# A change to a kernel

A Trainium2 kernel in raw Bass. Each change is traced through the code before it is run; then its result is given, and at the end why.

## The inputs

From the reference program:

~~~python
D_MODEL = 1024
BATCH = 1
SEQ = 512
DEPTH = 2
HEAD_DIM = 64
GROUP_HEADS = 4
GROUP_WIDTH = GROUP_HEADS * HEAD_DIM
N_GROUPS = 4
D_MIX = N_GROUPS * GROUP_WIDTH
NSA_HEADS = GROUP_HEADS
GDN_HEADS = GROUP_HEADS
MLSTM_HEADS = GROUP_HEADS
CMP_STRIDE = 16
CMP_BLOCK = 2 * CMP_STRIDE
CMP_HIDDEN = 256
SLC_BLOCK = 64
N_SLC = 16
N_LOCAL_SLC = 2
WINDOW = 512
Q_BLOCK = 128
FORCE = 1e6
N_BUCKETS = 32
MAX_DISTANCE = 128
SC_WIDTH = 3
GDN_CONV = 4
GDN_CHUNK = 64
MLSTM_CHUNK = 64
D_FF = 2816
N_SUBLAYERS = 3
EPS = 1e-6
D_IN = sum(s for _, s in IN_LAYOUT)
D_MIX_2 = D_MODEL
D_SGU = D_MIX_2 // 2
SGU_GROUPS = 4
SGU_GROUP_DIM = D_SGU // SGU_GROUPS
CHUNK = 128
D_ATTN = D_MIX_2 - D_SGU
N_HEADS = 4
HEAD_DIM_2 = D_ATTN // N_HEADS // 2
V_HEAD_DIM = 2 * HEAD_DIM_2
ROT_DIM = HEAD_DIM_2 // 4
ROPE_THETA = 500000.0
CONV_WIDTH = 3
D_IN_2 = 2 * D_SGU + 3 * D_ATTN
_first_inputs = second_inputs
_narrow_inputs = second_inputs
_drawn_inputs = setup_inputs
def setup_inputs(seed=0):
    out = dict(first_inputs(seed))
    for name, value in second_inputs(seed + 1).items():
        if name != "x":
            out[name + "_2"] = value
    return out
def setup_inputs(seed=0):
    import zlib
    import numpy as np
    out = dict(_drawn_inputs(seed))
    spreads = {}
    factors = {'q_norm_g': 8.0,
     'k_norm_g': 8.0,
     'gdn_norm_g': 8.0,
     'mlstm_norm_g': 8.0,
     'mix_norm_g': 2.828,
     'lambda_q1_2': 4.917,
     'lambda_k1_2': 3.483}
    for name, (base, spread) in spreads.items():
        noise = np.random.default_rng([zlib.crc32(name.encode()), seed]).standard_normal(out[name].shape)
        drawn = base * np.exp(spread * noise) if base else spread * noise
        out[name] = jnp.asarray(drawn.astype(out[name].dtype))
    for name, factor in factors.items():
        out[name] = (out[name] * factor).astype(out[name].dtype)
    return out
~~~

## The kernel

This version passes the check below. Parts that the changes do not touch are left out, as marked.

~~~python
from contextlib import ExitStack
import numpy as np
import concourse.bass as bass
from concourse import mybir
F32 = mybir.dt.float32
F32R = mybir.dt.float32r
I32 = mybir.dt.int32
ALU = mybir.AluOpType
ACT = mybir.ActivationFunctionType
AX = mybir.AxisListType
P = 128
T = 512
TT = T // P
D = 1024
KT = D // P
# ... lines 16 to 28 left out
ADA_DN1 = 5
# ... lines 30 to 32 left out
ADA_DN2 = 28
# ... lines 34 to 36 left out
U_IN = U_DN1 + 2 * KT
N_IN = 30
C_UNITS = 8
N_MIX = N_IN + C_UNITS
U_OUT = U_IN + N_MIX
# ... lines 42 to 84 left out
PA_Q, PA_KS, PA_KW, PA_KC, PA_VC, PA_VSW, PS, PB_B, PB_C, PB_X = 0, 2, 3, 4, 5, 6, 7, 8, 10, 12
PC_Q, PC_K, PC_V, PC_Z, PD_Q, PD_K, PD_V, PD_O = 14, 16, 18, 20, 22, 24, 26, 28
R_I, R_F, R_AL, R_BE = 32, 64, 68, 96
K_BE, K_GC, K_A, K_M, NCOL = 12, 16, 20, 24, 28
H = 4
HD = 64
NB = 32
NCB = 31
MASKED = -1e30
Y_EARLY = (PA_Q, PA_Q + 1, PB_B, PB_B + 1, PD_O, PD_O + 1)
Y_HIGH = (PA_VSW, PS, PB_X, PB_X + 1, PC_V, PC_V + 1)
NE = len(Y_EARLY)
K_EARLY = (0, 1, 2, 3, 6, 7)
K_LATE = (4, 5)
A_BANK = (4, 6)
TURN_BANK = (0, 1, 4, 5)
KQ_BANK = (6, 7, 2, 3)
PARTS = {"turned": (0, 6), "first_state": (6, 12), "u1": (12, 15), "s1": (15, 18), "u2": (18, 21), "s2": (21, 24),
         "u3": (24, 30), "last": (30, 42), "normed": (42, 48)}
HEAD_NORMS = ((PA_Q, 1.0, 1), (PA_Q + 1, 1.0, 1), (PA_KS, 1.0 / HD, 0), (PA_KW, 1.0 / HD, 0),
              (PC_K, 1.0, 0), (PC_K + 1, 1.0, 0), (PC_Q, 64.0, 1), (PC_Q + 1, 64.0, 1))
NORM_BANK = (4, 4, 4, 4, 0, 1, 6, 7)
SCALE_BANK = (2, 3, 4, 7)
ORDER = (PS, PD_V, PD_V + 1, PD_K, PD_Q, PD_K + 1, PD_Q + 1, PA_KC, PA_VC, PD_O, PD_O + 1,
         PA_Q, PA_Q + 1, PA_KS, PA_KW, PA_VSW, PC_K, PC_K + 1, PC_V, PC_V + 1, PC_Q, PC_Q + 1,
# ... lines 110 to 129 left out
    at = {}
# ... lines 131 to 199 left out
    at = {}
# ... lines 201 to 231 left out
X_ID, X_ONE, X_BO, X_CM, X_CMT, X_SA, X_CS, X_SG, X_EPS = 0, P, 2 * P, 3 * P, 4 * P, 5 * P, 5 * P + 4, 5 * P + 32, 5 * P + 33
# ... lines 233 to 241 left out
HALVES = (slice(0, W2), slice(W2, T))
# ... lines 243 to 246 left out
FIRST_COUNTS = {"w_in0": 704, "w_in1": 704, "w_hi": 88, "w_lo": 88, "w_used": 88, "sil": 4, "g_mul": 4, "g_hi": 44,
    "g_lo": 44, "x_new": 24, "x_mid": 16, "ada_in0": 480, "ada_in1": 480, "ada_in2": 96, "ada_in3": 96, "ada_sum": 72,
    "ada_done": 36, "mod_set": 10, "pool": 31, "sumsq": 3, "ms": 6, "ln": 19, "rstd": 6, "last_sq": 6, "hf": 48,
    "h_hi": 48, "h_lo": 48, "mixc_in0": 16, "mixc_in1": 16, "mixc_in2": 16, "mixc_in3": 16, "pm": 30, "cv": 24,
    "conv_silu": 6, "g_sig": 2, "sm_v": 9, "sm_a": 5, "ar_ps": 1, "colp": 1, "b_pool": 6, "b_cv": 6, "b_ss": 1,
    "b_rs": 1, "n_sq": 8, "n_ss": 8, "n_rs": 8, "n_out": 10, "d_nmp": 4, "d_nm": 4, "d_vt": 2, "d_vd": 2,
    "d_one": 1, "d_s": 16, "d_wd": 16, "d_wt": 28, "d_nd": 4, "d_post": 16, "d_sv": 16, "o_sq": 3, "o_v": 12,
    "o_rs": 3, "o_t": 6, "c_kt": 2, "c_v1": 16, "c_vt": 2, "c_a": 24, "c_bp": 2, "c_gp": 2, "c_grp": 4,
    "c_v2": 20, "c_kk": 4, "c_kq": 4, "c_qd": 3, "c_xt": 4, "c_nk": 24, "c_z": 24, "c_zc": 24, "c_xz": 20,
    "c_xu": 20, "c_zp": 24, "c_pu": 24, "c_u": 2, "c_uc": 2, "c_w": 2, "c_wc": 2, "c_wp": 3, "c_vn": 8,
    "c_o": 4, "c_od": 4, "c_sp": 3, "c_st": 12, "a_x2": 10, "a_x2h": 2, "a_x2l": 2, "a_v": 15,
    "a_v6": 1, "a_yc": 4, "a_exp": 4, "a_cmp": 9, "a_cv": 8,
    "a_s": 32, "a_l": 32, "a_nm": 8, "a_e": 32, "a_t": 32,
    "a_tc": 32, "a_pv": 32, "a_yv": 20, "y_hi": 8, "y_lo": 8, "x_half": 3, "half_ps": 3, "x_part": 8, "c_zero": 4, "o_used": 6, "sq0": 7,
    "r_in0": 352, "r_in1": 288, "q_sum": 80, "q_hi": 140, "q_lo": 140,
    "q_p": 200, "q_c": 20, "q_v": 160, "q_s": 60, "t_s": 8, "t_hi": 8, "t_lo": 8, "t_d": 2}
SECOND_COUNTS = {"w_in0": 704, "w_in1": 704, "w_hi": 88, "w_lo": 88, "w_used": 88, "sil": 22, "g_mul": 22, "g_hi": 22,
    "g_lo": 22, "x_new": 16, "ada_in0": 16, "ada_in1": 16, "mod_set": 1, "pool": 26, "sumsq": 2, "ms": 4,
    "ln": 12, "rstd": 4, "last_sq": 4, "hf": 32, "h_hi": 32, "h_lo": 32, "pm": 20, "conv_silu": 8, "b_pool": 1,
    "b_cv": 3, "b_ss": 1, "b_rs": 1, "n_sq": 4, "n_ss": 4, "n_rs": 4, "n_out": 4, "d_vt": 4, "d_vd": 4,
    "o_sq": 4, "o_v": 12, "o_rs": 4, "o_t": 4, "c_kt": 8, "c_v1": 8, "c_vt": 4, "c_a": 4, "c_v2": 8, "c_qd": 8,
    "c_z": 44, "c_xu": 88, "c_u": 4, "c_uc": 4, "c_w": 4, "a_v": 32, "a_cv": 16, "a_s": 32, "a_l": 32,
    "a_nm": 16, "a_e": 32, "a_t": 16, "a_tc": 16, "a_pv": 16, "a_yv": 16, "y_hi": 8, "y_lo": 8, "x_half": 2, "half_ps": 2}
ADA_START = {"ada_in0": 16, "ada_in1": 16, "ada_in2": 16, "ada_in3": 16}
def later(i):
    return not isinstance(i, int) or i > 0
# ... lines 273 to 323 left out
    return 11 + 2 * k
def n_c_kd(k):
# ... lines 326 to 337 stand in the diff
    return 3 + k
def n_a_hd(k):
# ... lines 340 to 396 left out
def build(nc, a, out):
    ctx = ExitStack()
    with ctx:
# ... lines 400 to 408 left out
        TB = 4 * T
# ... lines 410 to 457 left out
        pm = place("pm", [P, 2 * FT, T], at=o_g)
# ... lines 459 to 461 left out
        o_sq = o_misc - 4 * TB - 3 * TB
# ... lines 463 to 502 left out
        HR = pmv("HR", 33.90625, [P, TT, H])
# ... lines 504 to 516 left out
        YH = [pmv(f"YH{i}", t, [P, T], F32R) for i, t in enumerate(Y_HIGH)]
        YL = [pmv(f"YL{i}", t, [P, T], F32R) for i, t in enumerate(Y_EARLY)]
# ... lines 519 to 525 left out
        NN = [htv(f"NN{h}", 4 + h, [P, TT, P]) for h in range(H)]
# ... lines 527 to 529 left out
        TMP = [pmv(f"TMP{i}", 40 + i, [P, TT, P]) for i in range(2)]
        NK = TMP
# ... lines 532 to 536 left out
        EGP = [pmv(f"EGP{i}", PA_KC + i, [P, T]) for i in range(2)]
# ... lines 538 to 564 left out
        YQ = pmv("YQ", PD_Q, [P, TT, H * HD])
# ... lines 566 to 596 left out
        ident = cst[:, X_ID:X_ID + P]
# ... lines 598 to 605 left out
        bank = [ctx.enter_context(nc.psum_tensor(f"bank{i}", [P, 512], F32)) for i in range(8)]
# ... lines 607 to 610 left out
        def bc(ap, shape):
            return ap.broadcast_to(shape)
        S = Names()
# ... lines 614 to 621 left out
        S.const_in = sem("const_in", False)
        S.x_in = sem("x_in", False)
        S.x_turned = sem("x_turned", False)
        S.x_copied = sem("x_copied", False)
        S.tab_in = sem("tab_in", False)
        S.tab_set = sem("tab_set", False)
        S.bias_ps = sem("bias_ps", False)
        S.bias_sb = sem("bias_sb", False)
        S.bias_out = sem("bias_out", False)
        S.skew_in = sem("skew_in", False)
        S.bm_ps = sem("bm_ps", False)
        S.bm_set = sem("bm_set", False)
        S.cb_set = sem("cb_set", False)
        S.fin = sem("fin", False)
        S.stored = sem("stored", False)
        S.pos_in = sem("pos_in", False)
        S.trig_v = sem("trig_v", False)
        S.trig_a = sem("trig_a", False)
        S.flat = sem("flat", False)
        S.cond = sem("cond", False)
        S.sq0 = sem("sq0")
        S.sq0_used = sem("sq0_used", False)
        S.ada0_done = sem("ada0_done", False)
        S.w_in0 = sem("w_in0")
        S.w_in1 = sem("w_in1")
        S.w_hi = sem("w_hi")
        S.w_lo = sem("w_lo")
        S.w_used = sem("w_used")
        S.sil = sem("sil")
        S.g_mul = sem("g_mul")
        S.g_hi = sem("g_hi")
        S.g_lo = sem("g_lo")
        S.x_new = sem("x_new")
        S.x_mid = sem("x_mid")
        S.x_part = sem("x_part")
        S.r_in0 = sem("r_in0")
        S.r_in1 = sem("r_in1")
        S.r_in = [S.r_in0, S.r_in1]
        S.q_sum = sem("q_sum")
        S.q_hi = sem("q_hi")
        S.q_lo = sem("q_lo")
        S.q_p = sem("q_p")
        S.q_c = sem("q_c")
        S.q_v = sem("q_v")
        S.q_s = sem("q_s")
        S.t_s = sem("t_s")
        S.t_hi = sem("t_hi")
        S.t_lo = sem("t_lo")
        S.t_d = sem("t_d")
        S.c_zero = sem("c_zero")
        S.o_used = sem("o_used")
        S.x_half = sem("x_half")
        S.par_in = sem("par_in", False)
        S.ada_in0 = sem("ada_in0")
        S.ada_in1 = sem("ada_in1")
        S.ada_in2 = sem("ada_in2")
        S.ada_in3 = sem("ada_in3")
        S.ada_sum = sem("ada_sum")
        S.ada_done = sem("ada_done")
        S.mod_set = sem("mod_set")
        S.pool = sem("pool")
        S.sumsq = sem("sumsq")
        S.ms = sem("ms")
        S.ln = sem("ln")
        S.rstd = sem("rstd")
        S.last_sq = sem("last_sq")
        S.half_ps = sem("half_ps")
        S.hf = sem("hf")
        S.h_hi = sem("h_hi")
        S.h_lo = sem("h_lo")
        S.mixc_in0 = sem("mixc_in0")
        S.mixc_in1 = sem("mixc_in1")
        S.mixc_in2 = sem("mixc_in2")
        S.mixc_in3 = sem("mixc_in3")
        S.pm = sem("pm")
        S.cv = sem("cv")
        S.conv_silu = sem("conv_silu")
        S.g_sig = sem("g_sig")
        S.sm_v = sem("sm_v")
        S.sm_a = sem("sm_a")
        S.ar_ps = sem("ar_ps")
        S.colp = sem("colp")
        S.b_pool = sem("b_pool")
        S.b_cv = sem("b_cv")
        S.b_ss = sem("b_ss")
        S.b_rs = sem("b_rs")
        S.n_sq = sem("n_sq")
        S.n_ss = sem("n_ss")
        S.n_rs = sem("n_rs")
        S.n_out = sem("n_out")
        S.d_nmp = sem("d_nmp")
        S.d_nm = sem("d_nm")
        S.d_vt = sem("d_vt")
        S.d_vd = sem("d_vd")
        S.d_one = sem("d_one")
        S.d_s = sem("d_s")
        S.d_wd = sem("d_wd")
        S.d_wt = sem("d_wt")
        S.d_nd = sem("d_nd")
        S.d_post = sem("d_post")
        S.d_sv = sem("d_sv")
        S.o_sq = sem("o_sq")
        S.o_v = sem("o_v")
        S.o_rs = sem("o_rs")
        S.o_t = sem("o_t")
        S.c_kt = sem("c_kt")
        S.c_v1 = sem("c_v1")
        S.c_vt = sem("c_vt")
        S.c_a = sem("c_a")
        S.c_bp = sem("c_bp")
        S.c_gp = sem("c_gp")
        S.c_grp = sem("c_grp")
        S.c_v2 = sem("c_v2")
        S.c_kk = sem("c_kk")
        S.c_kq = sem("c_kq")
        S.c_qd = sem("c_qd")
        S.c_xt = sem("c_xt")
        S.c_nk = sem("c_nk")
        S.c_z = sem("c_z")
        S.c_zc = sem("c_zc")
        S.c_xz = sem("c_xz")
        S.c_xu = sem("c_xu")
        S.c_zp = sem("c_zp")
        S.c_pu = sem("c_pu")
        S.c_u = sem("c_u")
        S.c_uc = sem("c_uc")
        S.c_w = sem("c_w")
        S.c_wc = sem("c_wc")
        S.c_wp = sem("c_wp")
        S.c_vn = sem("c_vn")
        S.c_o = sem("c_o")
        S.c_od = sem("c_od")
        S.c_sp = sem("c_sp")
        S.c_st = sem("c_st")
        S.a_x2 = sem("a_x2")
        S.a_x2h = sem("a_x2h")
        S.a_x2l = sem("a_x2l")
        S.a_v = sem("a_v")
        S.a_v6 = sem("a_v6")
        S.a_yc = sem("a_yc")
        S.a_exp = sem("a_exp")
        S.a_cmp = sem("a_cmp")
        S.a_cv = sem("a_cv")
        S.a_s = sem("a_s")
        S.a_l = sem("a_l")
        S.a_nm = sem("a_nm")
        S.a_e = sem("a_e")
        S.a_t = sem("a_t")
        S.a_tc = sem("a_tc")
        S.a_pv = sem("a_pv")
        S.a_yv = sem("a_yv")
        S.y_hi = sem("y_hi")
        S.y_lo = sem("y_lo")
        S.w_in = [S.w_in0, S.w_in1]
        S.ws_in = S.ada_in0
        S.bs_in = S.ada_in1
        S.ws_set = S.b_pool
        S.lam_v = S.b_cv
        S.lam_ps = S.b_ss
# ... lines 781 to 815 left out
        def at(s, n):
            return base[s.num] + n
# ... lines 818 to 821 left out
        def _(sp):
# ... lines 823 to 852 left out
            def columns(c, l, wait=True):
                if wait:
                    sp.wait_ge(S.ada_done, at(S.ada_done, c))
                s, _ = ada_slots(c)
                for j in range(2):
                    sp.dma_start(adaw[s + j][:, :], a["ada_w"][l, 2 * c + j]).then_inc(S.ada_in[s + j], 16)
# ... lines 859 to 970 left out
        def _(act):
# ... lines 972 to 998 left out
            def hi_ahead(ubase, i, n, tiles):
                hi(ubase + 2 * i + n + 2, ubase // 2 + i + 2, tiles, n)
# ... lines 1001 to 1211 left out
            def step(name, *k):
                r = slice(R_F, R_F + 8)
                if name == "gates":
                    act.activation(sma[r, :], par[r, C_SMA:C_SMA + 1], ACT.Exp).then_inc(S.sm_a, 1)
                    act.wait_ge(S.sm_v, at(S.sm_v, 2))
                    act.activation(smt[r, :], smt[r, :], ACT.Exp, scale=-1.0).then_inc(S.sm_a, 1)
                    act.wait_ge(S.sm_a, at(S.sm_a, 2))
                    act.activation(smt[r, :], smt[r, :], ACT.Ln, bias=ones[r, 0:1]).then_inc(S.sm_a, 1)
                elif name == "decay":
                    for p in (slice(0, 12), slice(R_BE, R_BE + 4)):
                        act.activation(pm[p, PS, :], pm[p, PS, :], ACT.Sigmoid).then_inc(S.g_sig, 1)
# ... lines 1223 to 1227 left out
                elif name == "gate_exps":
                    act.wait_ge(S.sm_v, at(S.sm_v, n_cols(1)))
                    act.activation(EM[:, :, :], COL[:, :, K_M:K_M + 4], ACT.Exp, scale=-1.0).then_inc(S.sm_a, 1)
                    act.activation(EGC[:, :, :], COL[:, :, K_GC:K_GC + 4], ACT.Exp).then_inc(S.sm_a, 1)
# ... lines 1232 to 1252 left out
                elif name == "hid_exp":
                    act.wait_ge(S.a_v, at(S.a_v, n_a_hb(1)))
                    act.activation(HIE[:, :, :], HID[:, :, :], ACT.Exp, scale=-1.0).then_inc(S.a_exp, 1)
# ... lines 1256 to 1258 left out
                elif name == "c_exp":
                    act.wait_ge(S.a_cv, at(S.a_cv, 4))
                    act.activation(LC[:, :, :, :], LC[:, :, :, :], ACT.Exp).then_inc(S.a_exp, 1)
# ... lines 1262 to 1267 left out
            def mixers_in():
                hi_in(3, KT)
                steps(1, 3)
                for p in range(2, N_MIX):
                    for q in range(4):
                        if q == split_at(p):
                            hi_in(p + 2, KT if p + 2 < N_MIX else NE)
                        steps(p, q)
                inverse_roots(range(4, 8))
            def mix_c():
                for p in range(2):
# ... lines 1279 to 1287 stand in the diff
                        act.activation(SEG[h][:, t, :], TMP[h % 2][:, t, :], ACT.Exp,
                                       bias=NGC[:, t, h:h + 1]).then_inc(S.c_a, 1)
                act.wait_ge(S.o_v, at(S.o_v, n_o_red(2)))
                inverse_root(HR[:, 0:1, :], HR[:, 0:1, :], 1.0 / (2 * P), eps, S.o_rs)
                act.wait_ge(S.o_rs, at(S.o_rs, 2))
                for t in range(TT):
                    mm = act.activation(YA[:, t, :], YA[:, t, :], ACT.Copy, scale=HR[:, 0, t:t + 1])
                mm.then_inc(S.o_v, 1)
# ... lines 1296 to 1298 left out
                for h in range(H):
                    act.wait_ge(S.c_xt, at(S.c_xt, h + 1))
                    act.activation(XX[h][:, :, :], bank[TURN_BANK[h]][:, :].rearrange("p (t c) -> p t c", t=TT),
                                   ACT.Copy).then_inc(S.c_a, 1)
                for k in range(1, 7):
                    for h in range(H):
                        act.wait_ge(S.c_z, at(S.c_z, 4 * k + h - 3))
                        if k == 1:
                            act.wait_ge(S.c_v2, at(S.c_v2, n_c_kd(h + 1)))
                        r, c = (slice(HD, P), slice(0, HD)) if k == 6 else (slice(0, P), slice(0, P))
                        act.activation(ZZ[h][r, :, c], bank[h][r, :].rearrange("p (t c) -> p t c", t=TT)[:, :, c],
                                       ACT.Copy).then_inc(S.c_zc, 1)
# ... lines 1311 to 1314 left out
                    elif k == 2:
                        act.wait_ge(S.o_v, at(S.o_v, n_o_y(2)))
                        early_high(4)
                    elif k == 3:
                        act.wait_ge(S.o_v, at(S.o_v, n_o_y(4)))
                        early_high(0)
                    elif k == 4:
                        act.wait_ge(S.n_out, at(S.n_out, len(HEAD_NORMS) + 2))
# ... lines 1323 to 1328 stand in the diff
                def out_high(u, tiles=NE):
                    hi(U_OUT + u, (U_OUT + u) // 2 + 1, tiles, u % 2)
# ... lines 1331 to 1337 left out
                for j in range(2):
                    act.wait_ge(S.o_v, at(S.o_v, n_o_y(5 + j)))
                    act.activation(hH[:, j, :], pm[:, PC_Z + j, :], ACT.Copy).then_inc(S.y_hi, 1)
                out_high(9, KT)
            def early_high(i0):
                for i in (i0, i0 + 1):
                    act.activation(YH[i][:, :], pm[:, Y_EARLY[i], :], ACT.Copy).then_inc(S.y_hi, 1)
# ... lines 1345 to 1419 left out
            def step2(name, *k):
# ... lines 1421 to 1428 left out
                elif name == "v_roots":
# ... lines 1430 to 1434 left out
                    for g in range(4):
                        act.activation(bank[2 + g][:, :], bank[2 + g][:, :], ACT.Exp, scale=-0.5).then_inc(S.n_rs, 1)
# ... lines 1437 to 1449 left out
                elif name == "y_split":
                    act.wait_ge(S.o_v, at(S.o_v, 3 * k[0] + 3))
# ... lines 1452 to 1461 left out
            def y_high(i):
                act.activation(YH2[i], pm[:, Y2_TILES[i], :], ACT.Copy).then_inc(S.y_hi, 1)
# ... lines 1464 to 1473 left out
            def mixers2():
# ... lines 1475 to 1487 left out
                act.wait_ge(S.o_v, at(S.o_v, 12))
# ... lines 1489 to 1492 left out
            def up2(ubase, next_tiles):
# ... lines 1494 to 1497 left out
                def turn(i, tiles, b=0):
                    if not later(i):
                        hi_seam(ubase, 3, ubase + 1)
                    elif isinstance(i, int) and i == 1:
                        hi_four(ubase, tiles)
                    else:
                        hi_ahead(ubase, i, 0, tiles)
# ... lines 1505 to 1515 stand in the diff
                turn(1, KT, 2)
                with act.Fori(2, FT - 1) as i:
# ... lines 1518 to 1544 left out
        def _(dve):
# ... lines 1546 to 1549 left out
            def first(c):
# ... lines 1551 to 1554 left out
            def lo_third(u, tiles=KT):
                dve.wait_ge(S.w_hi, at(S.w_hi, u + 1))
                dve.tensor_tensor(third[1][:, 0:tiles, :], wR[0][:, 0:tiles, :], third[0][:, 0:tiles, :].bitcast(F32),
                                  ALU.subtract).then_inc(S.w_lo, 1)
            def lo(u, tiles, n):
                dve.wait_ge(S.w_hi, at(S.w_hi, u + 1))
                dve.tensor_tensor(wL[n][:, 0:tiles, :], wR[n][:, 0:tiles, :], wH[n][:, 0:tiles, :].bitcast(F32),
                                  ALU.subtract).then_inc(S.w_lo, 1)
            def lo_in(p, tiles):
                dve.wait_ge(S.w_hi, at(S.w_hi, U_IN + p + 1))
                high, low = ((wH[0], wL[0]), (wH[1], wL[1]), third)[buffer(p)]
                dve.tensor_tensor(low[:, 0:tiles, :], wR[p % 2][:, 0:tiles, :], high[:, 0:tiles, :].bitcast(F32),
                                  ALU.subtract).then_inc(S.w_lo, 1)
# ... lines 1568 to 1574 left out
            def columns(c):
                for j in range(2):
                    dot(c, j)
            def sum_low(f, sub, i):
# ... lines 1579 to 1582 left out
                if t in (0, 3):
                    dve.tensor_tensor(tL[t][:, :, :], tF[t][:, :, :], tH[t][:, :, :].bitcast(F32), ALU.subtract).then_inc(S.t_lo, 1)
# ... lines 1585 to 1633 left out
            def chunk(f, sub, q0, q1, u, half, c=None):
                def strassen(q, last):
                    lo, hi = HALVES
# ... lines 1637 to 1691 left out
            def ffn(f, sub, n, ubase, udn, gates, ahead, part, rest=None):
                def pair_out(i, b):
# ... lines 1694 to 1699 left out
                    dve.tensor_tensor(gLc[:, i, :], gf[:, :], gHc[:, i, :].bitcast(F32), ALU.subtract).then_inc(S.g_lo, 1)
# ... lines 1701 to 1706 left out
                if f == 0:
                    columns(ADA_PRE)
                gates()
                for m in range(KT):
                    if m == KT - 1:
# ... lines 1712 to 1725 stand in the diff
                    dve.wait_ge(S.w_used, at(S.w_used, u + m + 1))
                    add_to_x(m, 2 + m % 2, sub)
                    if m + 2 < KT:
                        down_low(u, m + 2, 1)
                    if f == 0 and m < ADA_UP2 - ADA_FAR:
                        columns(ADA_FAR + m)
# ... lines 1732 to 1748 left out
            def lo_seam(u, i):
                dve.wait_ge(S.w_hi, at(S.w_hi, u + i + 1))
                high, low = W3[SEAM_W[i]]
                dve.tensor_tensor(low[:, 0:KT, :], wR[i % 2][:, 0:KT, :], high[:, 0:KT, :].bitcast(F32),
                                  ALU.subtract).then_inc(S.w_lo, 1)
            def down(ubase, sub, next_tiles, part, ahead=None, between=None):
# ... lines 1755 to 1759 left out
                def last():
# ... lines 1761 to 2091 left out
            def mixers_in():
# ... lines 2093 to 2101 left out
                for p in range(2, N_MIX):
                    for q in range(4):
                        if q == 3 and p in UNIT:
                            keep(UNIT[p])
                        if q == split_at(p):
                            lo_in(p + 2, KT if p + 2 < N_MIX else NE)
                        steps(p, q)
                combine(TT - 1)
# ... lines 2110 to 2117 stand in the diff
                    dve.wait_ge(S.c_kt, at(S.c_kt, p + 1))
                    dve.tensor_copy(KTM[p][:, :, :], v4(p)).then_inc(S.c_v1, 1)
                for p in range(2):
# ... lines 2121 to 2126 stand in the diff
                def cols(h):
                    return slice(h % 2 * HD, (h % 2 + 1) * HD)
                def scaled_k(h):
                    dve.tensor_tensor(KB[h // 2][:, :, cols(h)], KTM[h // 2][:, :, cols(h)], bc(BG[:, :, h:h + 1], [P, TT, HD]),
                                      ALU.mult).then_inc(S.c_v1, 1)
                def scaled_v(h):
                    dve.tensor_tensor(VB[h // 2][:, :, cols(h)], VTM[h // 2][:, :, cols(h)],
                                      bc(COL[:, :, K_BE + h:K_BE + h + 1], [P, TT, HD]), ALU.mult).then_inc(S.c_v1, 1)
                def masked(h):
                    dve.wait_ge(S.c_grp, at(S.c_grp, h + 1))
                    if h >= 2:
                        dve.wait_ge(S.c_a, at(S.c_a, n_c_seg(TT * (h - 1))))
                    dve.tensor_tensor(TMP[h % 2][:, :, :], v4(h), bc(causalT.unsqueeze(1), [P, TT, P]),
                                      ALU.add).then_inc(S.c_v1, 1)
                def keys(h):
                    dve.wait_ge(S.c_a, at(S.c_a, n_c_seg(TT * (h + 1))))
                    dve.wait_ge(S.c_kk, at(S.c_kk, h + 1))
                    dve.tensor_tensor(NN[h][:, :, :], v4(4 + h % 2), SEG[h][:, :, :], ALU.mult).then_inc(S.c_v2, 1)
                def first_inverse(h):
                    dve.wait_ge(S.c_v2, at(S.c_v2, n_c_nn(h + 1)))
                    dve.tensor_tensor(PP[h][:, :, :], NN[h][:, :, :], bc(LM[:, 0, :].unsqueeze(1), [P, TT, P]),
                                      ALU.mult).then_inc(S.c_v2, 1)
                    dve.wait_ge(S.c_v2, at(S.c_v2, n_c_n0(h + 1)))
                    dve.scalar_tensor_tensor(PP[h][:, :, :], PP[h][:, :, :], -1.0, bc(ident.unsqueeze(1), [P, TT, P]),
                                             ALU.mult, ALU.add).then_inc(S.c_v2, 1)
                def queries(h):
                    dve.wait_ge(S.c_kq, at(S.c_kq, h + 1))
                    dve.tensor_tensor(QK[h][:, :, :], v4(KQ_BANK[h]), SEG[h][:, :, :], ALU.mult).then_inc(S.c_v2, 1)
                def decayed_k(h):
                    dve.tensor_tensor(KD[h // 2][:, :, cols(h)], KTM[h // 2][:, :, cols(h)], bc(SEG[h][:, :, P - 1:P], [P, TT, HD]),
                                      ALU.mult).then_inc(S.c_v2, 1)
# ... lines 2158 to 2169 left out
                        dve.wait_ge(S.mixc_in0, at(S.mixc_in0, 16))
                    for h in (2 * p, 2 * p + 1):
                        first_inverse(h)
# ... lines 2173 to 2178 stand in the diff
                        if not last:
                            dve.wait_ge(S.c_xz, at(S.c_xz, u + 1))
                            dve.tensor_tensor(XX[h][:, :, :], XX[h][:, :, :], v4(4 + h % 2), ALU.subtract).then_inc(S.c_xu, 1)
                        dve.wait_ge(S.c_zp, at(S.c_zp, u + 1))
# ... lines 2183 to 2195 stand in the diff
                        for h in (2, 3):
                            scaled_k(h)
                            scaled_v(h)
                        for j in range(2):
                            dve.wait_ge(S.o_t, at(S.o_t, 2 + j + 1))
                            dve.tensor_scalar(pm[:, PA_Q + j, :], bank[A_BANK[j]][:, :], col(C_MIXA + j), None,
                                              ALU.mult).then_inc(S.o_v, 1)
                        dve.wait_ge(S.b_rs, at(S.b_rs, 1))
# ... lines 2204 to 2220 stand in the diff
                    dve.wait_ge(S.w_used, at(S.w_used, U_OUT + m + 1))
                    dve.scalar_tensor_tensor(xT[:, m, :], bank[m % 2][:, :], gate[:, KT + m:KT + m + 1], xT[:, m, :],
                                             ALU.mult, ALU.add).then_inc(S.x_part, 1)
                def values(t):
                    for p in range(2):
                        v = VN[:, 2 * p:2 * p + 2, :].rearrange("p h d -> p (h d)")
                        if t:
                            dve.tensor_tensor(v, UU[p][:, t, :], bank[4][:, p * P:(p + 1) * P],
                                              ALU.subtract).then_inc(S.c_vn, 1)
                        else:
                            dve.tensor_copy(v, UU[p][:, t, :]).then_inc(S.c_vn, 1)
                def state(t):
# ... lines 2233 to 2236 left out
                    else:
                        dve.wait_ge(S.c_qd, at(S.c_qd, 3))
# ... lines 2239 to 2267 left out
                for j in range(2):
                    dve.wait_ge(S.y_hi, at(S.y_hi, NE + j + 1))
                    dve.tensor_tensor(hH[:, 2 + j, :], pm[:, PC_Z + j, :], hH[:, j, :].bitcast(F32), ALU.subtract).then_inc(S.y_lo, 1)
# ... lines 2271 to 2457 left out
            def step2(name, *k):
# ... lines 2459 to 2490 left out
                elif name == "y_split" and k[0] == 2:
                    dve.wait_ge(S.y_lo, at(S.y_lo, 2))
# ... lines 2493 to 2539 left out
            def up2(ubase, next_tiles):
# ... lines 2541 to 2547 left out
                def turn(i, tiles, b=0):
                    if not later(i):
                        lo_seam(ubase, 3)
# ... lines 2551 to 2562 stand in the diff
                    dve.wait_ge(S.g_hi, at(S.g_hi, i + 1))
                    dve.tensor_tensor(gL[:, i, :], gf[:, :], gH[:, i, :].bitcast(F32), ALU.subtract).then_inc(S.g_lo, 1)
                turn(0, KT)
# ... lines 2566 to 2592 left out
        def _(pool):
# ... lines 2594 to 2615 left out
            def mixers_in():
# ... lines 2617 to 2625 left out
                pool.tensor_tensor(OQD[:, :, :], ODD[:, :, :], ODD[:, :, :], ALU.mult).then_inc(S.o_sq, 1)
# ... lines 2627 to 2631 left out
                pool.wait_ge(S.pm, at(S.pm, landed(PB_C + 1)))
                for j in range(2):
                    y = pm[:, PB_C + j, :]
                    pool.tensor_tensor(y, y, pm[:, PB_X + j, :], ALU.mult).then_inc(S.b_pool, 1)
                pool.wait_ge(S.pm, at(S.pm, landed(PB_B + 1)))
                for j in range(2):
                    pool.wait_ge(S.b_cv, at(S.b_cv, 3 * (j + 1)))
                    y = pm[:, PB_B + j, :]
                    pool.tensor_tensor(y, y, pm[:, PB_X + j, :], ALU.mult).then_inc(S.b_pool, 1)
                    pool.wait_ge(S.b_pool, at(S.b_pool, n_b_y(j + 1)))
                    pool.tensor_tensor(pm[:, PB_C + j, :], y, y, ALU.mult).then_inc(S.b_pool, 1)
                pool.wait_ge(S.a_yc, at(S.a_yc, 4))
                pool.tensor_tensor(YQ[:, :, :], YA[:, :, :], YA[:, :, :], ALU.mult).then_inc(S.o_sq, 1)
            def head_out(n, ready, count):
                pool.wait_ge(ready, at(ready, count))
                pool.tensor_tensor(OQ[:, :, :], OD[:, :, :], OD[:, :, :], ALU.mult).then_inc(S.o_sq, 1)
            def mix_c():
                def level(k):
                    for h in range(H):
                        u = 4 * k + h - 4
                        if u >= 2:
                            pool.wait_ge(S.c_z, at(S.c_z, u - 1))
                        else:
                            pool.wait_ge(S.c_v2, at(S.c_v2, n_c_p0(2 * h + 2)))
# ... lines 2656 to 2664 stand in the diff
                        pool.wait_ge(S.c_zero, at(S.c_zero, h))
                    pool.memset(PP[h][HD:P, :, 0:HD], 0.0).then_inc(S.c_zero, 1)
                pool.wait_ge(S.c_zero, at(S.c_zero, H))
                pool.wait_ge(S.c_a, at(S.c_a, n_c_egp(2)))
                pool.wait_ge(S.c_kq, at(S.c_kq, H))
                for p in range(2):
                    y = pm[:, PC_Q + p, :]
                    pool.tensor_tensor(y, y, EGP[p][:, :], ALU.mult).then_inc(S.c_qd, 1)
                pool.memset(SSt[:, :, :, :], 0.0).then_inc(S.c_qd, 1)
# ... lines 2674 to 2680 left out
            def ffn(f, n, ubase, udn, between=None):
# ... lines 2682 to 2691 left out
                def block_sum(t, x, y):
                    pool.tensor_tensor(tF[t][:, :, :], x[:, :, :], y[:, :, :], ALU.subtract).then_inc(S.t_s, 1)
# ... lines 2694 to 2766 left out
        def _(pe):
# ... lines 2768 to 2849 left out
            def strassen(f, q, j, t_done=False):
                lo = count(4, 3, q) + 7 * j
# ... lines 2852 to 2865 left out
            def classical(f, q, j=0, slot=5):
                def half(o, w, k0, start):
                    wh, wl = w
                    for k in range(TT):
                        r = k0 + k
                        pe.matmul(o, wh[:, k, :], hH[:, r, :], start=start and k == 0, stop=False)
                        pe.matmul(o, wl[:, k, :], hH[:, r, :], start=False, stop=False)
                        mm = pe.matmul(o, wh[:, k, :], hL[:, r, :], start=False, stop=not start and k == TT - 1)
                    return mm
                lo = count(4, 3, q) + 7 * j
# ... lines 2876 to 2951 left out
            def down(ubase, xbase, gdone, ss=None):
# ... lines 2953 to 2960 left out
                def last(m, b):
# ... lines 2962 to 2990 left out
            def warm(count, b=7):
                for _ in range(count):
                    pe.matmul(bank[b][:, 0:2 * P], ident, cst[:, 0:2 * P], start=True, stop=True)
# ... lines 2994 to 3036 left out
            def turn_tiles(b, src, sem):
                for t in range(TT):
                    mm = pe.transpose(bank[b][:, t * P:(t + 1) * P], src(t), ident)
                mm.then_inc(sem, 1)
# ... lines 3041 to 3044 left out
            def half(h):
                return slice(h % 2 * HD, (h % 2 + 1) * HD)
# ... lines 3047 to 3216 left out
                    head_sum(n)
            def mix_c():
                pe.wait_ge(S.conv_silu, at(S.conv_silu, 4))
# ... lines 3220 to 3228 stand in the diff
                    r = R_BE + 2 * p
                    for e in range(2):
# ... lines 3231 to 3250 stand in the diff
                            mm = pe.matmul(bank[b0 + e][:, t * P:(t + 1) * P],
                                           pm[half(e), PC_K + p, t * P:(t + 1) * P], r[half(e), t * P:(t + 1) * P],
# ... lines 3253 to 3255 left out
                def turn_first(h):
                    pe.wait_ge(S.c_v2, at(S.c_v2, n_c_p0(h + 1)))
                    turn_tiles(TURN_BANK[h], lambda t: PP[h][:, t, :], S.c_xt)
                by_key(0, 4, KBT[0][:, :], S.c_kk)
                by_key(0, KQ_BANK[0], pm[:, PC_Q, :], S.c_kq)
                pe.wait_ge(S.c_v1, at(S.c_v1, n_c_tmp(H)))
                pe.wait_ge(S.c_v2, at(S.c_v2, n_c_nn(2)))
# ... lines 3263 to 3271 left out
                def block64(t, e):
                    return slice(t * P + e * HD, t * P + (e + 1) * HD)
                def corner(t):
                    return slice(t * P + HD, (t + 1) * P)
                def square(k, h, last):
                    u = 4 * k + h - 4
                    pe.wait_ge(S.c_zc, at(S.c_zc, u + 1))
                    if later(k - 1) or h >= 2:
                        pe.wait_ge(S.c_pu, at(S.c_pu, u - 1))
                    if k == 1 and h < 2:
                        pe.wait_ge(S.c_a, at(S.c_a, n_c_x0(h + 3)))
                        pe.wait_ge(S.c_v2, at(S.c_v2, n_c_qk(h + 1)))
                    if k == 2 and h == 0:
                        pe.wait_ge(S.o_v, at(S.o_v, n_o_y(4)))
                    if k == 2 and h == 1:
                        pe.wait_ge(S.n_out, at(S.n_out, len(HEAD_NORMS) + 2))
# ... lines 3288 to 3291 left out
                    else:
                        for t in range(TT):
                            for e in range(2):
                                mm = pe.matmul(bank[4 + h % 2][half(e), block64(t, e)], PP[h][half(e), t, half(e)],
                                               ZZ[h][half(e), t, half(e)], start=True, stop=True)
                        mm.then_inc(S.c_xz, 1)
                        for t in range(TT):
                            for e in range(2):
# ... lines 3300 to 3308 stand in the diff
                                pe.wait_ge(S.c_v2, at(S.c_v2, n_c_qk(h + 1)))
                        if later(k - 1):
# ... lines 3311 to 3317 stand in the diff
                                    mm = pe.matmul(bank[h][half(e), block64(t, e)], NK[h % 2][half(e), t, half(e)],
# ... lines 3319 to 3332 stand in the diff
                pe.wait_ge(S.o_v, at(S.o_v, n_o_nrm(2)))
                for j in range(2):
                    turn_tiles(A_BANK[j], lambda t: YA[:, t, j * P:(j + 1) * P], S.o_t)
                pe.wait_ge(S.c_xu, at(S.c_xu, 4))
                for j in range(2):
                    pe.wait_ge(S.b_pool, at(S.b_pool, n_b_sq(j + 1)))
                    mm = pe.matmul(bank[5][:, :], ones, pm[:, PB_C + j, :], start=j == 0, stop=j == 1)
# ... lines 3340 to 3343 left out
            def out_parts(name):
                for i in range(*PARTS[name]):
                    u, k = i // NE, i % NE
                    if k == 0:
                        pe.wait_ge(S.w_lo, at(S.w_lo, U_OUT + u + 1))
                        if u >= 2:
                            pe.wait_ge(S.x_part, at(S.x_part, u - 1))
                    if u == 0:
                        pe.wait_ge(S.y_lo, at(S.y_lo, NE))
# ... lines 3353 to 3359 left out
            def out_late():
                pe.wait_ge(S.y_lo, at(S.y_lo, NE + 2))
# ... lines 3362 to 3385 left out
            def mix_c_scan():
# ... lines 3387 to 3405 left out
                pe.wait_ge(S.c_qd, at(S.c_qd, 2))
                pe.wait_ge(S.c_v2, at(S.c_v2, n_c_kd(H)))
# ... lines 3408 to 3431 left out
                out_parts("last")
                head_out(2)
                out_parts("normed")
# ... lines 3435 to 3440 stand in the diff
                    mean_square(1, 0)
                ffn(0, U_UP1, U_DN1, 0, 0, next_square, None if l else bias_tables, start=l == 0)
# ... lines 3443 to 3446 left out
                warm(WARM)
# ... lines 3448 to 3489 left out
            def y_turn(h):
# ... lines 3491 to 3493 left out
                elif h >= 2:
                    pe.wait_ge(S.o_v, at(S.o_v, 3 * (h - 1) + 3))
                pe.wait_ge(S.o_v, at(S.o_v, 3 * h + 2))
                turn_tiles(7, lambda t: YD[:, t, h * P:(h + 1) * P], S.o_t)
            def step2(name, *k):
# ... lines 3499 to 3505 left out
                elif name == "v_turn":
                    for g in range(4):
                        pe.wait_ge(S.n_out, at(S.n_out, g + 1))
# ... lines 3509 to 3719 left out
def layout(inputs):
# ... lines 3721 to 3750 left out
    first = ada[:, 0:2 * KT]
# ... lines 3752 to 3790 left out
~~~

## The check

Each version is built for the chip and then run in the instruction-level simulator with its race detector on. The run must end, and the outputs must be finite and agree with the reference within bounds. A version can fail by a data race, a semaphore race, a deadlock, NaN or inf, wrong values, a read of memory that it has not written, or a refusal by the build. The simulator fills memory that was never written with NaN and refuses most reads of bytes that still belong to an earlier tile. The race detector takes semaphore waits and drains, with what follows from them, as order. Queue order serves between TensorE's matmuls and transposes, except in the row-tile case below; on another engine it does not order a compute instruction's write after an earlier compute instruction's read, whatever the distance. It also counts as data races, when nothing orders them, two engines on one PSUM bank and 32-partition quadrant, reads included; two matmuls from different row tiles of one tiling mode into one bank and quadrant; and two Pool instructions in which different Q7 cores both read or both write the same 16 partitions, the cores being counted from each operand's start partition. A wait on an engine's compute instruction covers its earlier compute instructions. Most reads of SBUF or PSUM bytes last written under another tensor's name are refused, padding included.

## Change 1, to the kernel above

~~~diff
--- before.py
+++ after.py
@@ -326,12 +326,12 @@
     return 12 + 2 * k
 def n_c_vtc(k):
     return k
+def n_c_seg(k):
+    return 2 + k
+def n_c_x0(k):
+    return 18 + k
 def n_c_egp(k):
-    return 2 + k
-def n_c_seg(k):
-    return 4 + k
-def n_c_x0(k):
-    return 20 + k
+    return 22 + k
 def n_a_hc(k):
     return k + 1
 def n_a_hb(k):
@@ -1279,9 +1279,6 @@
                     act.wait_ge(S.c_vt, at(S.c_vt, p + 1))
                     act.activation(VTM[p][:, :, :], bank[2 + p][:, :].rearrange("p (t c) -> p t c", t=TT),
                                    ACT.Copy).then_inc(S.c_a, 1)
-                for p in range(2):
-                    act.wait_ge(S.c_gp, at(S.c_gp, p + 1))
-                    act.activation(EGP[p][:, :], bank[6 + p][:, :], ACT.Exp).then_inc(S.c_a, 1)
                 for h in range(H):
                     act.wait_ge(S.c_v1, at(S.c_v1, n_c_tmp(h + 1)))
                     for t in range(TT):
@@ -1323,6 +1320,9 @@
                         early_high(2)
                     elif k == 5:
                         hi_third(U_OUT + 2, NE)
+                for p in range(2):
+                    act.wait_ge(S.c_gp, at(S.c_gp, p + 1))
+                    act.activation(EGP[p][:, :], bank[4 + p][:, :], ACT.Exp).then_inc(S.c_a, 1)
                 for p in range(2):
                     act.wait_ge(S.c_w, at(S.c_w, p + 1))
                     act.activation(WW[p][:, :], bank[2 + p][:, :], ACT.Copy).then_inc(S.c_wc, 1)
@@ -1505,11 +1505,14 @@
                     act.wait_ge(S.w_used, at(S.w_used, ubase + 2 * i + 1))
                     act.wait_ge(S.g_mul, at(S.g_mul, i))
                     last_tap(i, 0, b)
+                    first = isinstance(i, int) and i == 1
+                    if first:
+                        hi_ahead(ubase, i, 1, tiles)
                     act.wait_ge(S.f_conv, at(S.f_conv, 4 * i + 2))
                     act.activation(sil[:, :], xn[:, 0, :], ACT.Silu).then_inc(S.sil, 1)
                     act.wait_ge(S.w_used, at(S.w_used, ubase + 2 * i + 2))
                     last_tap(i, 1, b + 1)
-                    if later(i):
+                    if later(i) and not first:
                         hi_ahead(ubase, i, 1, tiles)
                 act.preload_act_table(ACT.Silu)
                 turn(0, KT)
@@ -1712,14 +1715,15 @@
                         group2(f, Q_A)
                         group1(f, Q_A)
                         single(f, Q_A, "1b", 2, 2)
-                        columns((ADA_DN1, ADA_DN2)[f] + m)
+                        columns((ADA_DN1, ADA_DN2)[f] + m - 1)
                     dve.wait_ge(S.w_used, at(S.w_used, udn + m + 1))
                     add_to_x(m, 2 + m % 2, sub, S.x_mid)
                     if m + 2 < KT:
                         down_low(udn, m + 2, 0)
-                    if m < KT - 1:
+                    if m < KT - 2:
                         columns((ADA_DN1, ADA_DN2)[f] + m)
                 group3(f, Q_A)
+                columns((ADA_DN1, ADA_DN2)[f] + KT - 1)
                 u = udn + KT
                 chunk(f, sub, Q_A, NQ - 1, u, 1, None if f else ADA_UPB)
                 for m in range(KT - 1):
@@ -2110,8 +2114,6 @@
                 compressed_add(1)
                 for n in range(4, 8):
                     norm_out(n)
-                dve.wait_ge(S.o_sq, at(S.o_sq, 2))
-                dve.tensor_reduce(HR[:, 0, :], YQ[:, :, :], AX.X, ALU.add).then_inc(S.o_v, 1)
             def mix_c():
                 v4 = lambda b: bank[b][:, :].rearrange("p (t c) -> p t c", t=TT)
                 for p in range(2):
@@ -2121,6 +2123,8 @@
                     dve.wait_ge(S.c_bp, at(S.c_bp, p + 1))
                     dve.wait_ge(S.c_vt, at(S.c_vt, 2))
                     dve.tensor_tensor(KBT[p][:, :], pm[:, PC_K + p, :], bank[4 + p][:, :], ALU.mult).then_inc(S.c_v1, 1)
+                dve.wait_ge(S.o_sq, at(S.o_sq, 2))
+                dve.tensor_reduce(HR[:, 0, :], YQ[:, :, :], AX.X, ALU.add).then_inc(S.o_v, 1)
                 dve.wait_ge(S.sm_v, at(S.sm_v, n_bg(1)))
                 dve.wait_ge(S.c_v1, at(S.c_v1, n_c_ktc(2)))
                 dve.wait_ge(S.c_a, at(S.c_a, n_c_vtc(2)))
@@ -2173,6 +2177,11 @@
                 for h in range(H):
                     queries(h)
                     decayed_k(h)
+                def early_low(i0):
+                    for n in range(2):
+                        i = i0 + n
+                        dve.wait_ge(S.y_hi, at(S.y_hi, (3, 5, 1)[i0 // 2] + n))
+                        dve.tensor_tensor(YL[i][:, :], pm[:, Y_EARLY[i], :], YH[i][:, :].bitcast(F32), ALU.subtract).then_inc(S.y_lo, 1)
                 def level(k, last=False):
                     for h in range(H):
                         u = 4 * k + h - 4
@@ -2183,13 +2192,10 @@
                         if last:
                             r, c = slice(0, HD), slice(HD, P)
                             dve.tensor_scalar(PP[h][r, :, c], v4(6 + h % 2)[r, :, c], -1.0, None, ALU.mult).then_inc(S.c_pu, 1)
+                            if h == 1:
+                                early_low(4)
                         else:
                             dve.tensor_tensor(PP[h][:, :, :], PP[h][:, :, :], v4(6 + h % 2), ALU.subtract).then_inc(S.c_pu, 1)
-                def early_low(i0):
-                    for n in range(2):
-                        i = i0 + n
-                        dve.wait_ge(S.y_hi, at(S.y_hi, (3, 5, 1)[i0 // 2] + n))
-                        dve.tensor_tensor(YL[i][:, :], pm[:, Y_EARLY[i], :], YH[i][:, :].bitcast(F32), ALU.subtract).then_inc(S.y_lo, 1)
                 for k in range(1, 7):
                     level(k, k == 6)
                     if k == 1:
@@ -2204,17 +2210,11 @@
                         for j in range(2):
                             y = pm[:, PB_B + j, :]
                             dve.scalar_tensor_tensor(y, y, col(C_MIXB + j), bank[5][:, :], ALU.mult, ALU.mult).then_inc(S.n_out, 1)
-                    elif k == 2:
-                        early_low(4)
-                    elif k == 3:
-                        early_low(0)
-                    elif k == 4:
-                        early_low(2)
-                    elif k == 5:
-                        lo_third(U_OUT + 2, NE)
                 for p in range(2):
+                    early_low(2 * p)
                     dve.wait_ge(S.c_u, at(S.c_u, p + 1))
                     dve.tensor_copy(UU[p][:, :, :], v4(p)).then_inc(S.c_uc, 1)
+                lo_third(U_OUT + 2, NE)
                 def out_low(u, tiles=NE):
                     lo(U_OUT + u, tiles, u % 2)
                 def add_part(m):
@@ -2551,12 +2551,15 @@
                     elif not isinstance(i, int) or i > 1:
                         lo(ubase + 2 * i + 2, tiles, 0)
                     taps(i, 0, b)
+                    first = isinstance(i, int) and i == 1
+                    if first:
+                        lo(ubase + 2 * i + 3, tiles, 1)
                     taps(i, 1, b + 1)
                     if not later(i):
                         lo(ubase + 4, tiles, 0)
                     dve.wait_ge(S.sil, at(S.sil, i + 1))
                     dve.tensor_tensor(gf[:, :], xn[:, 1, :], sil[:, :], ALU.mult).then_inc(S.g_mul, 1)
-                    if later(i):
+                    if later(i) and not first:
                         lo(ubase + 2 * i + 3, tiles, 1)
                     dve.wait_ge(S.g_mul, at(S.g_mul, i + 1))
                     dve.tensor_copy(gH[:, i, :], gf[:, :]).then_inc(S.g_hi, 1)
@@ -2656,9 +2659,9 @@
                         pool.tensor_tensor(NK[h % 2][:, :, :], NN[h][:, :, :],
                                            bc(LM[:, k:k + 1, :], [P, TT, P]), ALU.mult).then_inc(S.c_nk, 1)
                 pool.wait_ge(S.c_a, at(S.c_a, n_c_seg(TT * H)))
-                for k in range(1, 7):
+                for k in range(1, 6):
                     level(k)
-                pool.wait_ge(S.c_nk, at(S.c_nk, 24))
+                pool.wait_ge(S.c_nk, at(S.c_nk, 20))
                 for h in range(H):
                     pool.wait_ge(S.c_pu, at(S.c_pu, 17 + h))
                     if h:
@@ -3220,9 +3223,6 @@
                 pe.wait_ge(S.a_l, at(S.a_l, 8 * H))
                 for p in range(2):
                     turn_tiles(2 + p, lambda t: pm[:, PC_V + p, t * P:(t + 1) * P], S.c_vt)
-                pe.wait_ge(S.n_out, at(S.n_out, 6))
-                for p in range(2):
-                    turn_tiles(p, lambda t: pm[:, PC_K + p, t * P:(t + 1) * P], S.c_kt)
                 pe.wait_ge(S.a_yv, at(S.a_yv, n_a_y(TT - 1)))
                 pe.wait_ge(S.a_yc, at(S.a_yc, 3))
                 for p in range(2):
@@ -3231,20 +3231,16 @@
                         mm = pe.matmul(bank[4 + p][half(e), :], bc(ident[:, r + e:r + e + 1], [P, HD]), pm[:, PS, :],
                                        start=True, stop=True)
                     mm.then_inc(S.c_bp, 1)
-                pe.wait_ge(S.n_out, at(S.n_out, 8))
+                pe.wait_ge(S.n_out, at(S.n_out, 6))
                 for p in range(2):
-                    r = R_AL + 2 * p
-                    for e in range(2):
-                        mm = pe.matmul(bank[6 + p][half(e), :], bc(ident[:, r + e:r + e + 1], [P, HD]), pm[:, PS, :],
-                                       start=True, stop=True)
-                    mm.then_inc(S.c_gp, 1)
+                    turn_tiles(p, lambda t: pm[:, PC_K + p, t * P:(t + 1) * P], S.c_kt)
                 pe.wait_ge(S.c_v1, at(S.c_v1, n_c_ktc(2)))
                 pe.wait_ge(S.c_a, at(S.c_a, n_c_vtc(2)))
                 for h in range(H):
                     pe.matmul(bank[h][:, :], bc(ident[:, R_AL + h:R_AL + h + 1], [P, P]), pm[:, PS, :], start=True,
                               stop=True).then_inc(S.c_grp, 1)
                 pe.wait_ge(S.c_v1, at(S.c_v1, n_c_kbt(2)))
-                pe.wait_ge(S.c_a, at(S.c_a, n_c_egp(2)))
+                pe.wait_ge(S.n_out, at(S.n_out, 8))
                 def by_key(p, b0, r, sem):
                     for t in range(TT):
                         for e in range(2):
@@ -3300,9 +3296,16 @@
                                 mm = pe.matmul(bank[6 + h % 2][half(e), block64(t, e)], ZZ[h][half(e), t, half(e)],
                                                PP[h][half(e), t, half(e)], start=True, stop=True)
                     mm.then_inc(S.c_zp, 1)
+                def decay_rows(p):
+                    r = R_AL + 2 * p
+                    for e in range(2):
+                        mm = pe.matmul(bank[4 + p][half(e), :], bc(ident[:, r + e:r + e + 1], [P, HD]), pm[:, PS, :],
+                                       start=True, stop=True)
+                    mm.then_inc(S.c_gp, 1)
                 def level(k, last=False):
                     for h in range(H):
-                        pe.wait_ge(S.c_nk, at(S.c_nk, 4 * k + h - 3))
+                        if not last:
+                            pe.wait_ge(S.c_nk, at(S.c_nk, 4 * k + h - 3))
                         if k == 1:
                             pe.wait_ge(S.c_a, at(S.c_a, n_c_x0(h + 1)))
                             if h >= 2:
@@ -3311,7 +3314,7 @@
                             pe.wait_ge(S.c_xu, at(S.c_xu, 4 * k + h - 7))
                         for t in range(TT):
                             if last:
-                                mm = pe.matmul(bank[h][half(1), block64(t, 0)], NK[h % 2][half(0), t, half(1)],
+                                mm = pe.matmul(bank[h][half(1), block64(t, 0)], NN[h][half(0), t, half(1)],
                                                XX[h][half(0), t, half(0)], start=True, stop=True)
                             else:
                                 for e in range(2):
@@ -3319,14 +3322,14 @@
                                                    XX[h][half(e), t, half(e)], start=True, stop=True)
                         mm.then_inc(S.c_z, 1)
                         if last and h == 3:
-                            warm(1, 4)
+                            decay_rows(0)
                         if h:
                             square(k, h - 1, last)
                         if last and 0 < h < 3:
-                            warm(h, 3)
+                            warm(1, 3)
+                    if last:
+                        decay_rows(1)
                     square(k, H - 1, last)
-                    if last:
-                        warm(1, 4)
                 level(1)
                 pe.wait_ge(S.c_xu, at(S.c_xu, 3))
                 pe.wait_ge(S.c_pu, at(S.c_pu, 3))
@@ -3435,6 +3438,7 @@
                 out_late()
             def layer1(l):
                 if l == 0:
+                    warm(24)
                     pe.wait_ge(S.mod_set, at(S.mod_set, 2))
                     warm(3)
                 def next_square():
~~~

### Trace

1. The diff in order.
 - Counters: `n_c_seg` becomes 2+k, `n_c_x0` 18+k, `n_c_egp` 22+k on `c_a`.
 - ScalarE `mix_c`: the `EGP` exponentials move from before `SEG` to after the inverse levels, reading banks 4 and 5 instead of 6 and 7.
 - ScalarE and VectorE `up2`: at i == 1 the second weight split moves earlier.
 - VectorE `ffn`: the `columns` calls shift by one place.
 - VectorE: the `YQ` reduction into `HR` moves from `mixers_in` into `mix_c`.
 - VectorE: `early_low` and `lo_third` move later.
 - Pool: `level` runs k = 1..5, and the wait on `c_nk` becomes 20.
 - TensorE: the key turns move after `c_bp`, the `c_gp` matmuls become `decay_rows` inside level 6 on banks 4 and 5, the last level reads `NN` instead of `NK`, and warm-ups change, with `warm(24)` added at l == 0.

2. Does the `c_a` numbering fit the new order? ScalarE issues 2 `VTM` copies (1..2), 4 heads times 4 `SEG` (3..18), 4 `XX` copies (19..22), then 2 `EGP` (23..24). `n_c_seg(16)` = 18, `n_c_x0(4)` = 22, `n_c_egp(2)` = 24. The total remains `"c_a": 24`. The numbering closes.

3. Do the ADA columns keep their order? Before, m = 0..6 called DN+m after the add, and m = 7 called DN+7 inside its block. Now m = 0..5 call DN+m, the m = 7 block calls DN+6, and DN+7 follows `group3`. The sequence 0..7 is unchanged, so the slots and the `ada_done` counts stay in order.

4. Does the moved `HR` reduction keep its place among the `o_v` counts? In the printed lines it was the last instruction of VectorE `mixers_in`; it now follows the `KTM` and `KBT` work, which increments only `c_v1`. The next printed `o_v` increment is ScalarE's, behind `act.wait_ge(S.o_v, at(S.o_v, n_o_red(2)))`. The producer wait `dve.wait_ge(S.o_sq, at(S.o_sq, 2))` moves with it. This closes on the printed lines.

5. Is `NN` a legal source for the last level? `NN[h]` is written by VectorE `keys(h)`, under its own name. `first_inverse` waits `c_v2` for it, and TensorE waits `n_c_nn(2)`, then by level 6 has followed every head's chain. The used block is rows `half(0)`, columns `half(1)`; whether the level-6 mask kept that whole block depends on `LM`, which is not printed. The memory exists under the right name.

6. What sits in banks 4 and 5 when `decay_rows` writes them? At last and h == 3, `decay_rows(0)` writes bank 4 in two column halves, then increments `c_gp`. Level 6 has no `xz` product there, since `square(k, h, last)` writes only the corner product for the last level. The level-5 `xz` uses of banks 4 and 5 are drained through `c_xu`, since level 6 waits `c_xu` at 4*6+h-7 = 17+h, so h = 3 waits 20. The PSUM target looks ordered.

7. What does `decay_rows` read? The moving operand is `pm[:, PS, :]`, with PS = 7. Formerly it was read before `c_grp`, ahead of the inverse levels. Now the read occurs in level 6. Is tile 7 still the gate rows by then?
 The output splits are `YH = [pmv(f"YH{i}", t, [P, T], F32R) for i, t in enumerate(Y_HIGH)]` with `Y_HIGH = (PA_VSW, PS, PB_X, PB_X + 1, PC_V, PC_V + 1)`. Entry 1 is PS, so `YH[1]` covers tile 7 of `pm`: 512 fp32 values per partition, the same span that `pm[:, 7, :]` covers.

8. When is `YH[1]` written? In ScalarE's level loop:
 `elif k == 3: act.wait_ge(S.o_v, at(S.o_v, n_o_y(4)))`, then `early_high(0)`.
 `early_high(0)` runs i = 0 and 1: `act.activation(YH[i][:, :], pm[:, Y_EARLY[i], :], ACT.Copy)`. For i = 1 it overwrites all of tile 7 with the high part of `pm[:, PA_Q + 1, :]`. This write is in the passing code, where the `R_AL` products had already finished.

9. Can TensorE reach `decay_rows(0)` before that copy? Trips by hand: in level 6, h = 1 calls `square(6, 0, True)` with u = 20, which waits `c_zc` at 21. ScalarE's increment 21 is its k = 6, h = 0 copy, queued after the k = 3 `early_high(0)`. A wait on an engine's compute instruction covers its earlier compute instructions. By h == 3, TensorE has also passed `square(6, 1, True)`, waiting `c_zc` at 22. `decay_rows(0)` and `decay_rows(1)` therefore always come after the write of `YH[1]`. The order is certain, so this is no race: the bytes of tile 7 were last written under `YH1`, and the matmul reads them under `pm`. No printed line rewrites PS through `pm` in between, and ScalarE's level loop goes on only to the `ZZ` copies and other splits. Were such a read allowed, `EGP` would be the exponential of part of the A mixer's output rather than of the decay rows. The first layer already reaches this.

10. Does Pool's shortened loop leave another fault? It increments `c_nk` 4 times for each of five levels, 20 in all, while `FIRST_COUNTS` still says `"c_nk": 24`, which had been exactly 6*4. `at` returns `base[s.num] + n`; the code that advances `base` is left out. If it advances by that table, layer 1 has base 24 over a real value of 20. TensorE's first wait would then need 25, Pool's fifth product (u = 4), and that needs a new `c_z` that TensorE has not made. That would hang, but only in the second layer.

11. Do the moved `early_low` calls and the `up2` splits fail earlier? `early_low(4)` at last, h == 1 waits `y_hi` 1 and 2; `early_low(0)` waits 3 and 4; `early_low(2)` waits 5 and 6. ScalarE issues splits 4,5, then 0,1, then 2,3 in that same order, so the waits close. In `up2` both engines move the same split for i == 1 only, and its buffer wait `w_used` lies inside unprinted helpers.

12. Ranking. The read of `pm[:, PS, :]` after `YH1` has taken those bytes is certain on every schedule and falls in the first layer. The stale `c_nk` total could stop only the next layer. The forecast is a refused read of another tensor's bytes at `decay_rows(0)`.

Verdict before the run: it reads memory that it has not written, or goes out of bounds (chance of passing: 4 in 100).

### Result

The version read memory that it had not written, or went out of bounds.

~~~text
RuntimeError: Attempt to read data for sbuf tensor pm_80 (id: 38) accessed memory that's potentially conflicting with
  - YH1_141 (line 408, 
~~~

## Trying a fix

Steps 7 to 9 found it: `pm_80` is `decay_rows`' read of tile 7 and `YH1_141` its last writer; the message is cut after "line 408,". `early_high(0)` must follow `c_gp`, with its `y_hi` counts reordered. Step 10's stale `c_nk` total needs 20.

~~~diff
--- before.py
+++ after.py
@@ -253,5 +253,5 @@
     "d_one": 1, "d_s": 16, "d_wd": 16, "d_wt": 28, "d_nd": 4, "d_post": 16, "d_sv": 16, "o_sq": 3, "o_v": 12,
     "o_rs": 3, "o_t": 6, "c_kt": 2, "c_v1": 16, "c_vt": 2, "c_a": 24, "c_bp": 2, "c_gp": 2, "c_grp": 4,
-    "c_v2": 20, "c_kk": 4, "c_kq": 4, "c_qd": 3, "c_xt": 4, "c_nk": 24, "c_z": 24, "c_zc": 24, "c_xz": 20,
+    "c_v2": 20, "c_kk": 4, "c_kq": 4, "c_qd": 3, "c_xt": 4, "c_nk": 20, "c_z": 24, "c_zc": 24, "c_xz": 20,
     "c_xu": 20, "c_zp": 24, "c_pu": 24, "c_u": 2, "c_uc": 2, "c_w": 2, "c_wc": 2, "c_wp": 3, "c_vn": 8,
     "c_o": 4, "c_od": 4, "c_sp": 3, "c_st": 12, "a_x2": 10, "a_x2h": 2, "a_x2l": 2, "a_v": 15,
@@ -1313,7 +1313,4 @@
                         act.wait_ge(S.o_v, at(S.o_v, n_o_y(2)))
                         early_high(4)
-                    elif k == 3:
-                        act.wait_ge(S.o_v, at(S.o_v, n_o_y(4)))
-                        early_high(0)
                     elif k == 4:
                         act.wait_ge(S.n_out, at(S.n_out, len(HEAD_NORMS) + 2))
@@ -1324,4 +1321,6 @@
                     act.wait_ge(S.c_gp, at(S.c_gp, p + 1))
                     act.activation(EGP[p][:, :], bank[4 + p][:, :], ACT.Exp).then_inc(S.c_a, 1)
+                act.wait_ge(S.o_v, at(S.o_v, n_o_y(4)))
+                early_high(0)
                 for p in range(2):
                     act.wait_ge(S.c_w, at(S.c_w, p + 1))
@@ -2181,5 +2180,5 @@
                     for n in range(2):
                         i = i0 + n
-                        dve.wait_ge(S.y_hi, at(S.y_hi, (3, 5, 1)[i0 // 2] + n))
+                        dve.wait_ge(S.y_hi, at(S.y_hi, (5, 3, 1)[i0 // 2] + n))
                         dve.tensor_tensor(YL[i][:, :], pm[:, Y_EARLY[i], :], YH[i][:, :].bitcast(F32), ALU.subtract).then_inc(S.y_lo, 1)
                 def level(k, last=False):
~~~

ScalarE now writes `YH[1]` only after `c_gp` 2, so both `decay_rows` read the gate rows first. The splits run 4, 5, 2, 3, 0, 1, and `early_low` waits in that numbering; VectorE's wait closes no cycle, as `c_gp` needs only level 6. With `c_nk` at 20 the second layer should start on the true count. The main risk is a left-out wait on `y_hi` or `c_nk`, or a race in unprinted buffer helpers. Chance of passing: 72 in 100.

The patched version passed the check.

The pass confirms the moved `early_high(0)` and the renumbered waits together in the simulator; the version was not run on a chip, and no run tested the `c_nk` total alone. The patch cures the fault and keeps `decay_rows` in level 6 on banks 4 and 5. Of the two copies in `early_high(0)`, only that of `YH[1]`, on tile 7, had to follow `c_gp`; by the printed lines `YH[0]` could have stayed at k == 3 with `y_hi` numbered for it, which no run tried.

## Why change 1 failed

The rule is that most reads under one tensor's name are refused where the bytes were last written under another's; it comes from the check's statement. Before the change the `c_gp` matmuls ran ahead of the levels, and ScalarE waited on `c_gp` for `EGP` before its own level loop, so those reads of tile 7 were done by k == 3. A chip would be harmed as well: by the code, the matmul would read split mixer output as decay rows.

The trace in hindsight. The forecast was right. Steps 7 to 9 decided it and hold: `YH[1]` on tile 7, written at k == 3, read in level 6. The counts recount: `c_a` 2+16+4+2 = 24, `c_zc` 22 at u = 21, `c_nk` 5*4 = 20. Step 6 has one slip: `bank[4 + p][half(e), :]` names two partition halves with all 512 columns, not two column halves; its bank order is unaffected. Step 10's second fault rested on the unprinted code that advances `base`; the patched version sets 20, which matches five levels, and the failing run stopped at the read, so the hang was not seen. Step 5 left the level-6 mask in `LM` open; the pass supports reading `NN` there in the simulator only. Step 11 holds for the order of the failing version; the patched version runs the splits 4, 5, 2, 3, 0, 1. Its `up2` buffer waits stay in unprinted helpers.

To carry over. When a read is moved later, list every tensor placed on the same bytes and find whether any is written between the old place and the new one; when a loop loses a trip, recount its semaphore's entry in the per-layer totals.
